# A change to a kernel

A Trainium2 kernel in Tile. Each change is traced through the code before it is run; then its result is given, and at the end why.

## The inputs

From the reference program:

~~~python
D_MODEL = 2048
BATCH = 1
SEQ = 256
DEPTH = 1
MLA_HEADS = 16
MLA_Q_RANK = 512
MLA_KV_RANK = 512
MLA_NOPE = 128
MLA_ROPE = 64
MLA_V = 128
MLA_QK_DIM = MLA_NOPE + MLA_ROPE
ROPE_THETA = 10000.0
FOX_HEADS = 16
FOX_HEAD_DIM = 128
FOX_FORGET_BIAS = 2.0
MLA_WIDTH = MLA_HEADS * MLA_V
FOX_WIDTH = FOX_HEADS * FOX_HEAD_DIM
MIX_WIDTH = MLA_WIDTH + FOX_WIDTH
Q_BLOCK = 128
PEER_HEADS = 8
PEER_QUERY_DIM = 256
PEER_HALF = PEER_QUERY_DIM // 2
PEER_N_KEYS = 128
PEER_N_EXPERTS = PEER_N_KEYS * PEER_N_KEYS
PEER_TOPK = 16
PEER_BLOCK = 128
NORM_EPS = 1e-6
IN_SPLIT_SIZES = (MLA_Q_RANK, MLA_KV_RANK, MLA_ROPE,
                  FOX_WIDTH, FOX_WIDTH, FOX_WIDTH, FOX_HEADS,
                  MLA_WIDTH, FOX_WIDTH)
IN_WIDTH = sum(IN_SPLIT_SIZES)
IN_SPLIT_POINTS = tuple(sum(IN_SPLIT_SIZES[:i + 1]) for i in range(len(IN_SPLIT_SIZES) - 1))
DEPTH_2 = 2
D_MIX = D_MODEL
A_HEADS = 4
A_HEAD_DIM = 128
A_QK_HALF = A_HEAD_DIM // 2
D_A = A_HEADS * A_HEAD_DIM
def setup_inputs(seed=0):
    out = dict(first_inputs(seed))
    for name, value in second_inputs(seed + 1).items():
        if name != "x":
            out[name + "_2"] = value
    return out
def setup_inputs(seed=0):
    import zlib
    import numpy as np
    out = dict(_drawn_inputs(seed))
    spreads = {}
    factors = {'mix_norm_g': 3.51,
     'b_gate': 6.904,
     'mla_q_latent_g': 7.251,
     'mla_kv_latent_g': 6.288,
     'mla_q_norm_g': 7.778,
     'mla_k_norm_g': 7.678,
     'fox_q_norm_g': 5.106,
     'fox_k_norm_g': 5.751,
     'diff_lambda_2': 6.771,
     'diff_head_gain_2': 30.409,
     'conv_b_2': 8.0,
     'conv_ln_g_2': 31.742,
     'conv_ln_b_2': 28.775}
    for name, (base, spread) in spreads.items():
        noise = np.random.default_rng([zlib.crc32(name.encode()), seed]).standard_normal(out[name].shape)
        drawn = base * np.exp(spread * noise) if base else spread * noise
        out[name] = __import__('jax').numpy.asarray(drawn.astype(out[name].dtype))
    for name, factor in factors.items():
        out[name] = (out[name] * factor).astype(out[name].dtype)
    return out
~~~

## The kernel

This version passes the check below. Parts that the changes do not touch are left out, as marked.

~~~python
import math
from contextlib import ExitStack
import numpy as np
import concourse.bass as bass
import concourse.tile as tile
from concourse import mybir
from concourse._compat import with_exitstack
F32 = mybir.dt.float32
F32R = mybir.dt.float32r
BF16 = mybir.dt.bfloat16
I32 = mybir.dt.int32
U32 = mybir.dt.uint32
AF = mybir.ActivationFunctionType
OP = mybir.AluOpType
AX = mybir.AxisListType
P, T, D, TB = 128, 256, 2048, 2
NEG = -1.0e30
PACE = 3.7
QT = 64
ALPHA = 4.0 ** 0.25
TWO_PI = 2.0 * math.pi
SHARED = {"rope": "k2", "pick": "k2", "ti": "k1"}
VEC = {}
# ... lines 24 to 28 left out
NVEC = _n
END = object()
class Task:
    def __init__(self, gen, after, at, apart, lane):
        self.gen, self.after, self.apart, self.lane = gen, [a for a in after if a is not None], apart, lane
        self.due = self.end = at + apart
        self.done = self.started = False
class Tasks:
    def __init__(self, apart, most):
        self.queue, self.apart, self.most, self.tick = [], apart, most, 0
        self.gap, self.free = [0, 0, 0, 0], [0, 0, 0, 0]
    def add(self, gen, after=(), apart=None, lane=0):
        t = Task(gen, list(after), self.tick, self.apart if apart is None else apart, lane)
        self.queue.append(t)
        return t
    def ready(self, t):
        return all(a.done and self.tick >= a.end for a in t.after) and self.tick >= t.due
    def step(self):
        self.tick += 1
        for lane in range(4):
            if self.tick < self.free[lane]:
                continue
            running = sum(t.started for t in self.queue if t.lane == lane)
            for t in self.queue:
                if t.lane != lane or (not t.started and running >= self.most) or not self.ready(t):
                    continue
                t.started = True
                self.free[lane] = max(self.free[lane], self.tick - 1) + self.gap[lane]
                wait = next(t.gen, END)
                if wait is END:
                    t.done, t.end = True, self.tick + t.apart
                    self.queue.remove(t)
                else:
                    t.due = max(t.due, self.tick - 1) + (t.apart if wait is None else wait)
                break
    def flush(self, tasks):
        for t in tasks:
            while not t.done:
                self.step()
class Job:
    def __init__(self, src, mm, pre=None, post=None, need=None, cols=2048, mid=None, by_token=False):
        self.src, self.mm, self.pre, self.post, self.need, self.cols, self.mid = src, mm, pre, post, need, cols, mid
        self.by_token = by_token
@with_exitstack
def hybrid_block_kernel(ctx: ExitStack, tc: tile.TileContext, a: dict, out: bass.AP):
    nc = tc.nc
    V, A, G, PE = nc.vector, nc.scalar, nc.gpsimd, nc.tensor
    const = ctx.enter_context(tc.tile_pool(name="const", bufs=1))
    res = ctx.enter_context(tc.tile_pool(name="res", bufs=1))
    wp = ctx.enter_context(tc.tile_pool(name="wp", bufs=4))
    s4p = ctx.enter_context(tc.tile_pool(name="s4p", bufs=16))
    s2p = ctx.enter_context(tc.tile_pool(name="s2p", bufs=7))
    smp = ctx.enter_context(tc.tile_pool(name="smp", bufs=24))
    accp = ctx.enter_context(tc.tile_pool(name="accp", bufs=4, space=bass.MemoryType.PSUM))
    sidep = ctx.enter_context(tc.tile_pool(name="sidep", bufs=4, space=bass.MemoryType.PSUM))
    dram = ctx.enter_context(tc.tile_pool(name="dram", bufs=1, space=bass.MemoryType.DRAM))
    ctx.enter_context(tc.manual_schedule())
    count = [0]
    def nm(s):
        count[0] += 1
        return f"{s}_{count[0]}"
    def s4(shape, dt=F32):
        return s4p.tile([P] + shape, dt, tag="s4", name=nm("s4"))
    def s2(shape, dt=F32):
        return s2p.tile([P] + shape, dt, tag="s2", name=nm("s2"))
    def small(n):
        t = smp.tile([P, 32], F32, tag="sm", name=nm("sm"))
        return t[:, 0:n]
    def kept(shape, dt=F32, name="kept", p=P):
        if name in SHARED:
            return const.tile([p] + shape, dt, name=nm(name), tag=SHARED[name], bufs=2)
        return const.tile([p] + shape, dt, name=nm(name))
    def acc():
        return accp.tile([P, 512], F32, tag="acc", name=nm("acc"))
    def side():
        return sidep.tile([P, 512], F32, tag="side", name=nm("side"))
    def row_bcast(src, off, n):
        return bass.AP(tensor=src.tensor, offset=src.offset + off, ap=[[0, P], [1, n]])
    X = res.tile([P, TB, D], F32, name="X")
# ... lines 108 to 112 left out
    def warm_up(n):
        ps = side()
        for _ in range(n):
            PE.matmul(ps, lhsT=warm[:, 0:P], rhs=warm, start=True, stop=True)
# ... lines 117 to 124 left out
    def vcol(name, i=0):
        return vec[:, VEC[name] + i:VEC[name] + i + 1]
    def copy_scaled(dst, src, scale):
        A.activation(out=dst, in_=src, func=AF.Copy, scale=scale)
    def rsqrt(src, n, scale, eps, post=1.0, between=()):
# ... lines 130 to 136 left out
        for _ in range(3):
# ... lines 138 to 145 left out
    def split(hi, lo, src):
        A.copy(out=hi, in_=src)
        V.tensor_tensor(out=lo, in0=src, in1=hi.bitcast(F32), op=OP.subtract)
    def split_scaled(hi, lo, src, scale):
        A.activation(out=hi, in_=src, func=AF.Copy, scale=scale)
        V.scalar_tensor_tensor(out=lo, in0=src, scalar=scale, in1=hi.bitcast(F32), op0=OP.mult, op1=OP.subtract)
    def split_rows(hi, lo, src, gain, k):
        for i in range(2):
            A.activation(out=hi[:, i, :], in_=src[:, i, :], func=AF.Copy, scale=vcol(gain, k + i))
        for i in range(2):
            V.scalar_tensor_tensor(out=lo[:, i, :], in0=src[:, i, :], scalar=vcol(gain, k + i),
                                   in1=hi[:, i, :].bitcast(F32), op0=OP.mult, op1=OP.subtract)
    def transposed(src_of, n):
        for c in range(0, n, 2):
            pt = side()
            pv = pt.rearrange("p (c t) -> p c t", c=2)
            for i in range(min(2, n - c)):
                for tb in range(TB):
                    PE.transpose(pv[:, i, tb * P:(tb + 1) * P], src_of(c + i, tb), ident)
            yield pv, c
    XT = {}
    def new_xt():
        XT["h"] = res.tile([P, 16, T], F32R, tag="xh", name=nm("xh"))
        XT["l"] = res.tile([P, 16, T], F32R, tag="xl", name=nm("xl"))
    def xt_chunk(kg, gain):
        xh, xl = XT["h"], XT["l"]
        for pv, c in transposed(lambda c, tb: X[:, tb, (kg * 4 + c) * P:(kg * 4 + c + 1) * P], 4):
            k = kg * 4 + c
            if gain is None:
                split(xh[:, k:k + 2, :], xl[:, k:k + 2, :], pv)
            else:
                split_rows(xh[:, k:k + 2, :], xl[:, k:k + 2, :], pv, gain, k)
    tasks = Tasks(4, 4)
    jobs = []
    def passes(ps, lh, ll, kc, wh, wl, start, stop, tbs, low=None):
        for tb in tbs:
            t = slice(tb * P, (tb + 1) * P)
            if low is not True:
                PE.matmul(ps[tb], lhsT=lh[:, kc, t], rhs=wh, start=start, stop=False)
                PE.matmul(ps[tb], lhsT=lh[:, kc, t], rhs=wl, start=False, stop=False)
            if low is not False:
                PE.matmul(ps[tb], lhsT=ll[:, kc, t], rhs=wh, start=False, stop=stop)
    def block_jobs(srcs, post, get=None, pre=None, need=None, mid=None, first_by_token=False, by_token=False,
                   own=None):
        st = {}
        n = len(srcs)
        for kg, src in enumerate(srcs):
            def mm(c, wh, wl, tbs, low=None, kg=kg):
                lh, ll = own(kg) if own else get() if get else (XT["h"], XT["l"])
                if kg == 0 and c == 0 and tbs[0] == 0 and not low:
                    st["ps"] = [acc(), acc()]
                kc = kg * 4 + c
                passes(st["ps"], lh, ll, c if own else kc, wh, wl, kc == 0, kc == 4 * n - 1, tbs, low)
            def at_end(*tb):
                post(st["ps"], *tb)
            jobs.append(Job(src, mm, pre=(lambda *tb, kg=kg: pre(kg, *tb)) if pre else None,
                            post=at_end if kg == n - 1 else None, need=need if kg == 0 else None,
                            mid=(lambda kg=kg: mid(kg)) if mid else None,
                            by_token=by_token or (first_by_token and kg == 0)))
    def add_jobs(srcs, get, need, first=None, after=None, last_by_token=False):
        for n, src in enumerate(srcs):
# ... lines 207 to 210 left out
                        V.tensor_tensor(out=X[:, tb, c], in0=X[:, tb, c], in1=ps[tb], op=OP.add)
                    else:
                        V.scalar_tensor_tensor(out=X[:, tb, c], in0=X[:, tb, c], scalar=first, in1=ps[tb],
                                               op0=OP.mult, op1=OP.add)
                if after:
                    after(n, *tbs)
            block_jobs([src], post, get=get, need=need, by_token=last_by_token and n == len(srcs) - 1)
    S = {}
    def start(kg):
        if kg == 0:
            new_xt()
            S["xss"] = small(8)
        xt_chunk(kg, "mix")
        if kg > 0:
            start_sums(kg)
    def start_sums(kg):
        junk = s2([512])
        for tb in range(TB):
            A.activation(out=junk, in_=X[:, tb, kg * 512:(kg + 1) * 512], func=AF.Square,
                         accum_out=S["xss"][:, 4 * tb + kg:4 * tb + kg + 1])
    def start_norm():
        rx = kept([TB], name="rx")
        tot = small(2)
        V.tensor_reduce(out=tot, in_=S["xss"].rearrange("p (b i) -> p b i", b=TB), axis=AX.X, op=OP.add)
        V.tensor_copy(out=rx, in_=rsqrt(tot, 2, 1.0 / D, 1e-6))
        S["rx"] = rx
    def rx(tb):
        return S["rx"][:, tb:tb + 1]
    def latent_post(name, gain):
        def post(ps):
            raw = s4([TB, 512])
            sq = s4([TB, 512])
            ss = small(2)
            for tb in range(TB):
                copy_scaled(raw[:, tb], ps[tb], rx(tb))
                A.activation(out=sq[:, tb], in_=ps[tb], func=AF.Square, scale=rx(tb), accum_out=ss[:, tb:tb + 1])
            r = kept([TB], name="rl")
            V.tensor_copy(out=r, in_=rsqrt(ss, 2, 1.0 / 512, 1e-6))
            S[name + "_r"] = r
            h, l = s4([4, T], F32R), s4([4, T], F32R)
            S[name] = (h, l)
            def work():
                for pv, c in transposed(lambda c, tb: raw[:, tb, c * P:(c + 1) * P], 4):
                    split_rows(h[:, c:c + 2, :], l[:, c:c + 2, :], pv, gain, c)
                yield END
            S[name + "_t"] = tasks.add(work())
        return post
    def rope_tables():
        posi = kept([TB], I32, "posi")
        G.dma_start(out=posi, in_=a["pos"])
        fr = s2([32])
        G.dma_start(out=fr, in_=row_bcast(a["freq"], 0, 32))
        gains = s2([2, 64])
        G.dma_start(out=gains.rearrange("p a b -> p (a b)"), in_=row_bcast(a["ropeg"], 0, 128))
        yield
        posf = small(TB)
        V.tensor_copy(out=posf, in_=posi)
        ang, k, r, c = (s2([TB, 32]) for _ in range(4))
        V.tensor_tensor(out=ang, in0=posf[:, :, None].to_broadcast([P, TB, 32]),
                        in1=fr[:, None, :].to_broadcast([P, TB, 32]), op=OP.mult)
        magic = 1.5 * 2.0 ** 23
        V.tensor_scalar(out=k, in0=ang, scalar1=1.0 / TWO_PI, scalar2=magic, op0=OP.mult, op1=OP.add)
        V.tensor_scalar(out=k, in0=k, scalar1=-magic, scalar2=None, op0=OP.add)
        c1 = 6.28125
        c2 = math.floor((TWO_PI - c1) * 2.0 ** 21) / 2.0 ** 21
        c3 = TWO_PI - c1 - c2
        V.scalar_tensor_tensor(out=r, in0=k, scalar=-c1, in1=ang, op0=OP.mult, op1=OP.add)
        V.scalar_tensor_tensor(out=r, in0=k, scalar=-c2, in1=r, op0=OP.mult, op1=OP.add)
        V.scalar_tensor_tensor(out=r, in0=k, scalar=-c3, in1=r, op0=OP.mult, op1=OP.add)
        V.tensor_scalar(out=r, in0=r, scalar1=3.1415925, scalar2=-3.1415925, op0=OP.min, op1=OP.max)
        A.activation(out=c, in_=r, func=AF.Sin, scale=0.5)
        A.activation(out=r, in_=r, func=AF.Sin)
        V.tensor_tensor(out=c, in0=c, in1=c, op=OP.mult)
        V.tensor_scalar(out=c, in0=c, scalar1=-2.0, scalar2=1.0, op0=OP.mult, op1=OP.add)
        tab = kept([2, 4, TB, 32], name="rope")
        for i in range(2):
            for j, (tr, h) in enumerate(((c, 0), (r, 1), (r, 0), (c, 1))):
                V.tensor_tensor(out=tab[:, i, j], in0=tr,
                                in1=gains[:, i, None, h * 32:(h + 1) * 32].to_broadcast([P, TB, 32]), op=OP.mult)
        S["rope"] = tab
        yield END
    def rotate(dst, src, which, nh):
        tab = S["rope"]
        t = s2([TB, nh, 32])
        x1, x2 = src[:, :, :, 0:32], src[:, :, :, 32:64]
        o1, o2 = dst[:, :, :, 0:32], dst[:, :, :, 32:64]
        def tb_(j):
            return tab[:, which, j][:, :, None, :].to_broadcast([P, TB, nh, 32])
        V.tensor_tensor(out=o1, in0=x1, in1=tb_(0), op=OP.mult)
        V.tensor_tensor(out=t, in0=x2, in1=tb_(1), op=OP.mult)
        V.tensor_tensor(out=o1, in0=o1, in1=t, op=OP.subtract)
        V.tensor_tensor(out=o2, in0=x1, in1=tb_(2), op=OP.mult)
        V.tensor_tensor(out=t, in0=x2, in1=tb_(3), op=OP.mult)
        V.tensor_tensor(out=o2, in0=o2, in1=t, op=OP.add)
    def small_job():
        st = {}
        def mm(part, wh, wl, tbs):
            if part == 0:
                st["ps"] = acc()[0:80, 0:T]
            ps = st["ps"]
            for c in range(4):
                kc = part * 4 + c
                h, l = wh[:, c * 80:(c + 1) * 80], wl[:, c * 80:(c + 1) * 80]
                PE.matmul(ps, lhsT=h, rhs=XT["h"][:, kc, :], start=kc == 0, stop=False)
                PE.matmul(ps, lhsT=h, rhs=XT["l"][:, kc, :], start=False, stop=False)
                PE.matmul(ps, lhsT=l, rhs=XT["h"][:, kc, :], start=False, stop=kc == 15)
        def post():
            kT = s2([T])
            A.copy(out=kT[0:80, :], in_=st["ps"])
            kp = kept([TB, 80], name="kp")
            def work():
                pt = side()
                for tb in range(TB):
                    PE.transpose(pt[:, tb * 80:(tb + 1) * 80], kT[0:80, tb * P:(tb + 1) * P], ident[0:80, 0:80])
                for tb in range(TB):
                    copy_scaled(kp[:, tb], pt[:, tb * 80:(tb + 1) * 80], rx(tb))
                yield END
            t = tasks.add(work())
            S["key_t"] = tasks.add(key_work(kp), [S["rope_t"], t])
            S["forget_t"] = tasks.add(forget_work(kp), [t])
        jobs.append(Job(a["wsm"], mm, post=post, cols=1280))
    def key_work(kp):
        ssk = kept([TB], name="ssk")
        sq = s2([TB, 64])
        V.tensor_tensor(out=sq, in0=kp[:, :, 0:64], in1=kp[:, :, 0:64], op=OP.mult)
        V.tensor_reduce(out=ssk, in_=sq, axis=AX.X, op=OP.add)
        kr = kept([TB, 1, 64], name="kr")
        rotate(kr, kp[:, :, None, 0:64], 1, 1)
        S["ssk"], S["kr"] = ssk, kr
        yield END
    def forget_work(kp):
        bf = s2([16])
        G.dma_start(out=bf, in_=row_bcast(a["bforget"], 0, 16))
        tri = s4([TB, T])
        G.dma_start(out=tri.rearrange("p b t -> p (b t)"), in_=a["cst"][:, 256:768])
        z, u, lf = s2([TB, 16]), s2([TB, 16]), s2([TB, 16])
        S["fd"] = dram.tile([16, T], F32, name="fd")
        yield
        V.tensor_tensor(out=z, in0=kp[:, :, 64:80], in1=bf[:, None, :].to_broadcast([P, TB, 16]), op=OP.add)
        A.activation(out=u, in_=z, func=AF.Abs)
        A.activation(out=u, in_=u, func=AF.Exp, scale=-1.0)
        A.activation(out=u, in_=u, func=AF.Ln, bias=1.0)
        V.scalar_tensor_tensor(out=lf, in0=z, scalar=0.0, in1=u, op0=OP.min, op1=OP.subtract)
        yield
        pf = side()[0:16, 0:T]
        for tb in range(TB):
            PE.matmul(pf, lhsT=lf[:, tb], rhs=tri[:, tb, :], start=tb == 0, stop=tb == TB - 1)
        F = s2([T])
        A.activation(out=F[0:16], in_=pf, func=AF.Copy, scale=-1.0)
        G.dma_start(out=S["fd"], in_=F[0:16])
        yield END
    def forget_bias(g):
        f, f0 = s4([4, T]), s2([4, P])
        G.dma_start(out=f.rearrange("p h t -> p (h t)"), in_=row_bcast(S["fd"], 4 * g * T, 4 * T))
        yield 8
        mask = causal[:, None, 0:P].to_broadcast([P, 4, P])
        V.tensor_tensor(out=f0, in0=f[:, :, 0:P], in1=mask, op=OP.add)
        V.tensor_tensor(out=f[:, :, P:T], in0=f[:, :, P:T], in1=mask, op=OP.add)
        S["fbias", g] = (f0, f)
        yield END
    def raw_of(ps, scales=None):
        raw = s4([TB, 512])
        for tb in range(TB):
            if scales is None:
                A.copy(out=raw[:, tb], in_=ps[tb])
            else:
                copy_scaled(raw[:, tb], ps[tb], scales(tb))
        return raw
    def head_sums(raw, nh, w):
        sq = s4([TB, nh, w])
        rv = raw.rearrange("p b (h d) -> p b h d", h=nh)
        A.activation(out=sq, in_=rv, func=AF.Square)
        ss = small(TB * nh)
        V.tensor_reduce(out=ss, in_=sq.rearrange("p b h d -> p (b h) d"), axis=AX.X, op=OP.add)
        return ss
    def scale_heads(raw, r, nh, w):
        rv = raw.rearrange("p b (h d) -> p b h d", h=nh)
        V.tensor_tensor(out=rv, in0=rv,
                        in1=r.rearrange("p (b h) -> p b h", b=TB)[:, :, :, None].to_broadcast([P, TB, nh, w]),
                        op=OP.mult)
    def exchange(src):
        gt = s4([TB, 4, 4, 32])
        mem = dram.tile([P, TB, 4, P], F32, name=nm("xm"))
        for tb in range(TB):
            V.transpose(out=gt[:, tb].rearrange("p q b c -> p b q c"), in_=src[:, tb])
        G.dma_start(out=mem, in_=gt.rearrange("p t q b c -> p t q (b c)"))
        back = src.rearrange("p t (i x) -> p t i x", i=4)
        for q in range(4):
            G.dma_start(out=back[32 * q:32 * q + 32], in_=mem[:, :, q].rearrange("(i r) t x -> r t i x", i=4))
        yield 12
        return back.rearrange("p t i (b c) -> p (t i) b c", b=4), gt.rearrange("p t q b c -> p (t q b c)")
    def by_32(dst):
        return dst.rearrange("p b (g c) -> p g b c", c=32)
    def to_heads(raw, *gains):
        back, free = yield from exchange(raw)
        dsts = [free.rearrange("p (h t) -> p h t", h=4)] + [s4([4, T]) for _ in gains[1:]]
        for dst, gain in zip(dsts, gains):
            copy_scaled(by_32(dst), back, gain)
        return dsts if len(dsts) > 1 else dsts[0]
    def fox_norm(key, raw, gain, post):
        def work():
            ss = head_sums(raw, 4, P)
            yield
            r = rsqrt(ss, 8, 1.0 / P, 1e-6, post)
            scale_heads(raw, r, 4, P)
            yield
            S[key] = yield from to_heads(raw, gain)
            yield END
        return work()
    def softmax_block(sc, b0, b1, sums):
        pr = s2([384])
        mx, nmax = small(2), small(2)
        parts = ((slice(0, 128), b0), (slice(128, 384), b1))
        for i, (c, bias) in enumerate(parts):
            V.tensor_tensor_reduce(out=pr[:, c], in0=sc[:, c], in1=bias, scale=1.0, scalar=-3.0e38, op0=OP.add,
                                   op1=OP.max, accum_out=mx[:, i:i + 1])
        V.tensor_scalar(out=nmax, in0=mx, scalar1=-1.0, scalar2=None, op0=OP.mult)
        for i, (c, bias) in enumerate(parts):
            A.activation(out=pr[:, c], in_=pr[:, c], func=AF.Exp, bias=nmax[:, i:i + 1],
                         accum_out=sums[:, i:i + 1])
        return pr
    def weights_transposed(pr):
        pt = side()
        for i in range(3):
            PE.transpose(pt[:, i * P:(i + 1) * P], pr[:, i * P:(i + 1) * P], ident)
        pts = s2([384])
        V.tensor_copy(out=pts, in_=pt[:, 0:384])
        return pts
    def values(pts, v, h):
        o = side()
        hs = slice(h * P, (h + 1) * P)
        PE.matmul(o[:, 0:128], lhsT=pts[:, 0:128], rhs=v[:, 0, hs], start=True, stop=True)
        PE.matmul(o[:, 128:256], lhsT=pts[:, 128:256], rhs=v[:, 0, hs], start=True, stop=False)
        PE.matmul(o[:, 128:256], lhsT=pts[:, 256:384], rhs=v[:, 1, hs], start=False, stop=True)
        return o
    def attention(parts, b0, b1, v, y, h):
        sc = side()
        qk(sc, parts)
        sums, rs = small(2), small(2)
        pr = softmax_block(sc, b0, b1, sums)
        V.reciprocal(out=rs, in_=sums)
        yield
        pts = weights_transposed(pr)
        yield
        o = values(pts, v, h)
        for tb in range(TB):
            V.tensor_scalar(out=y[:, tb, h * P:(h + 1) * P], in0=o[:, tb * P:(tb + 1) * P], scalar1=rs[:, tb:tb + 1],
                            scalar2=0.5, op0=OP.mult, op1=OP.mult)
        yield END
    def qk(sc, parts):
        for q0, k1, o0 in ((0, P, 0), (P, T, P)):
            for i, (q, k) in enumerate(parts):
                PE.matmul(sc[:, o0:o0 + k1], lhsT=q[:, q0:q0 + P], rhs=k[:, 0:k1], start=i == 0,
                          stop=i == len(parts) - 1)
    def fox_group(g):
        keys = {}
        def post_q(ps):
            raw = raw_of(ps, rx)
            keys["q"] = tasks.add(fox_norm(("fq", g), raw, vcol("fq"), 128 ** -0.5))
        def post_k(ps):
            raw = raw_of(ps, rx)
            keys["k"] = tasks.add(fox_norm(("fk", g), raw, vcol("fk"), 1.0))
            keys["f"] = tasks.add(forget_bias(g), [S["forget_t"]])
        def post_v(ps):
            v = raw_of(ps, rx)
            y = s4([TB, 512])
            S["yf", g] = y
            S["yf_t", g] = []
            def head(h):
                qT, kT = S["fq", g], S["fk", g]
                f0, f = S["fbias", g]
                yield from attention([(qT[:, h], kT[:, h])], f0[:, h], f[:, h], v, y, h)
            for h in range(4):
                S["yf_t", g].append(tasks.add(head(h), [keys["q"], keys["k"], keys["f"]]))
        w = a["win"]
        block_jobs([w[2 + g, k] for k in range(4)], post_q)
        block_jobs([w[6 + g, k] for k in range(4)], post_k)
        block_jobs([w[10 + g, k] for k in range(4)], post_v)
    def rope_q_jobs():
        ssr = kept([TB, 16], name="ssr")
        for b in range(2):
            def post(ps, b=b):
                r = S["cq_r"]
                raw = raw_of(ps, lambda tb: r[:, tb:tb + 1])
                def work():
                    sq = s4([TB, 8, 64])
                    rv = raw.rearrange("p b (h d) -> p b h d", h=8)
                    A.activation(out=sq, in_=rv, func=AF.Square)
                    V.tensor_reduce(out=ssr[:, :, 8 * b:8 * b + 8], in_=sq, axis=AX.X, op=OP.add)
                    yield
                    dst = s4([TB, 8, 64])
                    rotate(dst, rv, 0, 8)
                    S["qrot", b] = dst
                    S["ssr"] = ssr
                    yield END
                S["qrot_t", b] = tasks.add(work(), [S["rope_t"]])
            block_jobs([a["wqr"][b]], post, get=lambda: S["cq"], need=lambda: [S["cq_t"]])
    def mla_group(g):
        keys = {}
        def rope_T(src, apart):
            dst = s4([2, 2, T]) if apart else s2([2, T])
            sv = src.rearrange("p b h d -> p b (h d)")
            for pv, c in transposed(lambda c, tb: sv[:, tb, c * P:(c + 1) * P], 2):
                if not apart:
                    A.copy(out=dst, in_=pv)
                for i in range(2 if apart else 0):
                    copy_scaled(dst[:, :, i], pv, halves[:, i:i + 1])
            return dst
        def post_q(ps):
            r = S["cq_r"]
            raw = raw_of(ps, lambda tb: r[:, tb:tb + 1])
            def work():
                ss = head_sums(raw, 4, P)
                yield
                ssv = ss.rearrange("p (b h) -> p b h", b=TB)
                V.tensor_tensor(out=ssv, in0=ssv, in1=S["ssr"][:, :, 4 * g:4 * g + 4], op=OP.add)
                r = rsqrt(ss, 8, 1.0 / 192, 1e-6, 192 ** -0.5)
                scale_heads(raw, r, 4, P)
                qr = s2([TB, 4, 64])
                V.tensor_tensor(out=qr, in0=S["qrot", g // 2][:, :, 4 * (g % 2):4 * (g % 2) + 4, :],
                                in1=r.rearrange("p (b h) -> p b h", b=TB)[:, :, :, None].to_broadcast([P, TB, 4, 64]),
                                op=OP.mult)
                yield 9
                qr = rope_T(qr, False)
                S["mq", g] = ((yield from to_heads(raw, vcol("mq"))), qr)
                yield END
            keys["q"] = tasks.add(work(), [S["qrot_t", g // 2]])
        def post_k(ps):
            r = S["ckv_r"]
            raw = raw_of(ps, lambda tb: r[:, tb:tb + 1])
            def work():
                ss = head_sums(raw, 4, P)
                yield
                ssv = ss.rearrange("p (b h) -> p b h", b=TB)
                V.tensor_tensor(out=ssv, in0=ssv, in1=S["ssk"][:, :, None].to_broadcast([P, TB, 4]), op=OP.add)
                r = rsqrt(ss, 8, 1.0 / 192, 1e-6)
                scale_heads(raw, r, 4, P)
                kr = s2([TB, 4, 64])
                V.tensor_tensor(out=kr, in0=S["kr"].to_broadcast([P, TB, 4, 64]),
                                in1=r.rearrange("p (b h) -> p b h", b=TB)[:, :, :, None].to_broadcast([P, TB, 4, 64]),
                                op=OP.mult)
                yield 9
                kr = rope_T(kr, True)
                S["mk", g] = ((yield from to_heads(raw, vcol("mk"))), kr)
                yield END
            keys["k"] = tasks.add(work(), [S["key_t"]])
        def post_v(ps):
            r = S["ckv_r"]
            v = raw_of(ps, lambda tb: r[:, tb:tb + 1])
            y = s4([TB, 512])
            S["ym", g] = y
            S["ym_t", g] = []
            def head(h):
                (qT, qr), (kT, kr) = S["mq", g], S["mk", g]
                parts = [(qT[:, h], kT[:, h]), (qr[:, h // 2], kr[:, h // 2, h % 2])]
                yield from attention(parts, causal[:, 0:128], causal[:, 128:384], v, y, h)
            for h in range(4):
                S["ym_t", g].append(tasks.add(head(h), [keys["q"], keys["k"]]))
        block_jobs([a["wqn"][g]], post_q, get=lambda: S["cq"], need=lambda: [S["cq_t"]])
        block_jobs([a["wkn"][g]], post_k, get=lambda: S["ckv"], need=lambda: [S["ckv_t"]])
        block_jobs([a["wv"][g]], post_v, get=lambda: S["ckv"])
    def merged_task(key, m, scale=None):
        def work():
            back, _ = yield from exchange(m)
            h, l = s4([4, T], F32R), s4([4, T], F32R)
            S[key] = (h, l)
            if scale is None:
                split(by_32(h), by_32(l), back)
            else:
                for b in range(4):
                    split_scaled(by_32(h)[:, :, b], by_32(l)[:, :, b], back[:, :, b], scale)
            yield END
        S[key + ("t",)] = tasks.add(work(), apart=7, lane=1)
    def gate_jobs(kind, g):
        b = 14 + g + (4 if kind == "f" else 0)
        st = {}
        def pre(kg):
            if kg == 0:
                st["b"] = s2([512])
                G.dma_start(out=st["b"], in_=row_bcast(a["bgate"], (b - 14) * 512, 512))
        def post(ps):
            z = s4([TB, 512])
            for tb in range(TB):
                V.scalar_tensor_tensor(out=z[:, tb], in0=ps[tb], scalar=rx(tb), in1=st["b"], op0=OP.mult, op1=OP.add)
            A.activation(out=z, in_=z, func=AF.Tanh, scale=0.5)
            tasks.flush(S["y" + kind + "_t", g])
            y = S["y" + kind, g]
            V.scalar_tensor_tensor(out=z, in0=z, scalar=1.0, in1=y, op0=OP.add, op1=OP.mult)
            merged_task(("m" + kind, g), z)
        block_jobs([a["win"][b, k] for k in range(4)], post, pre=pre)
    def out_jobs(kind, g, after=None):
        key = ("m" + kind, g)
        kg = g + (4 if kind == "f" else 0)
        add_jobs([a["wout"][kg, n] for n in range(4)], lambda: S[key], lambda: [S[key + ("t",)]], after=after)
    def start_next(kg):
        if kg == 0:
            start_sums(0)
        if kg < 3:
            start(kg + 1)
        else:
            start_norm()
            S["rope_t"] = tasks.add(rope_tables())
    block_jobs([a["win"][0, k] for k in range(4)], latent_post("cq", "cq"), mid=start_next)
    block_jobs([a["win"][1, k] for k in range(4)], latent_post("ckv", "ckv"))
    small_job()
    fox_group(0)
    rope_q_jobs()
    mla_group(0)
    fox_group(1)
    mla_group(1)
    gate_jobs("m", 0)
    gate_jobs("f", 0)
    fox_group(2)
    out_jobs("m", 0)
    out_jobs("f", 0)
    mla_group(2)
    gate_jobs("m", 1)
    gate_jobs("f", 1)
    out_jobs("m", 1)
    fox_group(3)
    out_jobs("f", 1)
    jobs[-4].pre = lambda: S.update(clear_t=tasks.add(clear_tables(), apart=8, lane=1))
    mla_group(3)
    gate_jobs("m", 2)
    gate_jobs("f", 2)
    out_jobs("m", 2)
    out_jobs("f", 2)
    gate_jobs("m", 3)
    gate_jobs("f", 3)
    def ffn_chunk(n):
        if n == 0:
            new_xt()
            S["fss"] = kept([TB, 4], name="fss")
            S["chunk_t"] = {}
        sq = s2([512])
        for tb in range(TB):
            A.activation(out=sq, in_=X[:, tb, n * 512:(n + 1) * 512], func=AF.Square,
                         accum_out=S["fss"][:, tb, n:n + 1])
        def work():
            xt_chunk(n, "ffn")
            if n == 3:
                rf = kept([TB], name="rf")
                tot = small(TB)
                V.tensor_reduce(out=tot, in_=S["fss"], axis=AX.X, op=OP.add)
                V.tensor_copy(out=rf, in_=rsqrt(tot, 2, 1.0 / D, 1e-6))
                S["rf"] = rf
            yield END
        S["chunk_t"][n] = tasks.add(work(), apart=3, lane=1)
    def need_chunk(kg):
        tasks.flush([S["chunk_t"][kg]])
    def rf(tb):
        return S["rf"][:, tb:tb + 1]
    out_jobs("m", 3)
    out_jobs("f", 3, after=ffn_chunk)
    def keys_load():
        kk = [s4([8, 128]) for _ in range(2)]
        for i in range(2):
            G.dma_start(out=kk[i].rearrange("p a b -> p (a b)"), in_=a["keys"][:, i * 1024:(i + 1) * 1024])
        S["keys"] = kk
    def top8x2(vals, idx, src):
        rest = s2([src.shape[1]])
        V.max(out=vals[:, 0:8], in_=src)
        V.max_index(out=idx[:, 0:8], in_max=vals[:, 0:8], in_values=src)
        V.match_replace(out=rest, in_to_replace=vals[:, 0:8], in_values=src, imm_value=-3.0e38)
        V.max(out=vals[:, 8:16], in_=rest)
        V.max_index(out=idx[:, 8:16], in_max=vals[:, 8:16], in_values=rest)
    def peer_q_jobs():
        S["tv"] = [kept([8, 16], name="tv") for _ in range(TB)]
        S["tp"] = [kept([8, 16], U32, "tp") for _ in range(TB)]
        S["ti"] = [kept([2, 8, 16], name="ti") for _ in range(TB)]
        S["pick"] = [kept([2, 2, 8, 8], name="pick") for _ in range(TB)]
        S["gates_t"] = []
        for b in range(4):
            def post(ps, b=b):
                raw = raw_of(ps, rf)
                sc = s4([TB, 4, 128])
                def work():
                    qT = s4([4, T])
                    for pv, c in transposed(lambda c, tb: raw[:, tb, c * P:(c + 1) * P], 4):
                        A.copy(out=qT[:, c:c + 2, :], in_=pv)
                    yield
                    kk = S["keys"][b // 2]
                    for tb in range(TB):
                        pt = side()
                        for c in range(4):
                            PE.matmul(pt[:, c * P:(c + 1) * P], lhsT=qT[:, c, tb * P:(tb + 1) * P],
                                      rhs=kk[:, 4 * (b % 2) + c, :], start=True, stop=True)
                        A.copy(out=sc[:, tb], in_=pt.rearrange("p (c n) -> p c n", c=4))
                    yield END
                t = tasks.add(work(), apart=3)
                def top(tb, hh):
                    h = 2 * b + hh
                    v1 = small(32).rearrange("p (a b) -> p a b", a=2)
                    iu = small(32).bitcast(U32).rearrange("p (a b) -> p a b", a=2)
                    for half in range(2):
                        top8x2(v1[:, half], iu[:, half], sc[:, tb, 2 * hh + half])
                        if half == 0:
                            yield
                    V.tensor_copy(out=S["ti"][tb][:, :, h, :], in_=iu)
                    yield
                    cand = s2([16, 16])
                    V.tensor_tensor(out=cand, in0=v1[:, 0][:, :, None].to_broadcast([P, 16, 16]),
                                    in1=v1[:, 1][:, None, :].to_broadcast([P, 16, 16]), op=OP.add)
                    top8x2(S["tv"][tb][:, h], S["tp"][tb][:, h], cand.rearrange("p a b -> p (a b)"))
                    yield END
                rs = []
                for tb in range(TB):
                    ts = [tasks.add(top(tb, hh), [t], 1, 2) for hh in range(2)]
                    rs.append(tasks.add(route(tb, b), ts, 1, 2))
                S["gates_t"].append(tasks.add(scatter(b), rs + [S["clear_t"]], 1, 3))
            block_jobs([a["wpq"][b, k] for k in range(4)], post, pre=peer_pace if b == 0 else None)
    def route(tb, b):
        hs = slice(2 * b, 2 * b + 2)
        tv, tp, ti = S["tv"][tb][:, hs], S["tp"][tb][:, hs], S["ti"][tb][:, :, hs]
        pick = S["pick"][tb]
        gp = s2([2, 2, 16])
        gate, place = gp[:, 0], gp[:, 1]
        ab = s2([2, 2, 16], U32)
        V.tensor_tensor(out=gate, in0=tv, in1=tv[:, :, 0:1].to_broadcast([P, 2, 16]), op=OP.subtract)
        V.tensor_scalar(out=ab[:, 0], in0=tp, scalar1=4, scalar2=None, op0=OP.logical_shift_right)
        V.tensor_scalar(out=ab[:, 1], in0=tp, scalar1=15, scalar2=None, op0=OP.bitwise_and)
        A.activation(out=gate, in_=gate, func=AF.Exp)
        abf, ie = s2([2, 2, 16]), s2([2, 2, 16])
        V.tensor_copy(out=abf, in_=ab)
        yield
        sm, rs = small(2), small(2)
        V.tensor_reduce(out=sm, in_=gate, axis=AX.X, op=OP.add)
        V.reciprocal(out=rs, in_=sm)
        V.tensor_tensor(out=gate, in0=gate, in1=rs[:, :, None].to_broadcast([P, 2, 16]), op=OP.mult)
        for i in range(2):
            eq = s2([2, 16, 16])
            V.tensor_tensor(out=eq, in0=abf[:, i][:, :, :, None].to_broadcast([P, 2, 16, 16]),
                            in1=S["iota"][:, None, None, 0:16].to_broadcast([P, 2, 16, 16]), op=OP.is_equal)
            V.tensor_tensor(out=eq, in0=eq, in1=ti[:, i][:, :, None, :].to_broadcast([P, 2, 16, 16]), op=OP.mult)
            V.tensor_reduce(out=ie[:, i], in_=eq, axis=AX.X, op=OP.add)
            yield
        V.scalar_tensor_tensor(out=abf[:, 0], in0=ie[:, 0], scalar=32.0,
                               in1=S["lane"][:, None, :].to_broadcast([P, 2, 16]), op0=OP.mult, op1=OP.add)
        V.scalar_tensor_tensor(out=place, in0=ie[:, 1], scalar=float(P * QT), in1=abf[:, 0], op0=OP.mult, op1=OP.add)
        for to in range(2):
            for half in range(2):
                dst = pick[half * QT:(half + 1) * QT, to, :, hs]
                rows, ks = slice(to * QT, (to + 1) * QT), slice(8 * half, 8 * half + 8)
                V.tensor_copy(out=dst[:, 0], in_=gate[rows, :, ks])
                V.tensor_copy(out=dst[:, 1].bitcast(U32), in_=place[rows, :, ks])
        yield END
    def scatter(b):
        for h in (2 * b, 2 * b + 1):
            for k in range(8):
                for q, gd in enumerate(S["gd"]):
                    pick = S["pick"][q // 2][:, q % 2]
                    G.indirect_dma_start(
                        out=gd.rearrange("p i (n o) -> (p i n) o", o=1),
# ... lines 764 to 767 left out
    def clear_tables():
        S["gd"] = [dram.tile([P, 2, P * 32], F32, name=f"gd{q}") for q in range(T // QT)]
        for i in range(4):
            for gd in S["gd"]:
                nc.sync.dma_start(out=gd[:, i // 2, i % 2 * 2048:(i % 2 + 1) * 2048].rearrange("p (a b) -> p a b", a=8),
                                  in_=warm.bitcast(F32)[:, None, :].to_broadcast([P, 8, 256]))
                yield
        yield END
    def expert_in_jobs(g):
        def post(ps):
            ga = s4([TB, 512])
            for tb in range(TB):
                A.activation(out=ga[:, tb], in_=ps[tb], func=AF.Gelu, scale=rf(tb))
            gt = s4([TB, 4, 4, 32])
            S["ad", g] = dram.tile([P, TB, 4, P], F32, name=f"ad{g}")
            def work():
                for tb in range(TB):
                    V.transpose(out=gt[:, tb].rearrange("p q b c -> p b q c"), in_=ga[:, tb])
                    yield
                G.dma_start(out=S["ad", g], in_=gt.rearrange("p t q b c -> p t q (b c)"))
                yield END
            tasks.add(work(), (), 1)
        block_jobs([a["ut"][g, k] for k in range(4)], post)
    def weights_load(g):
        tasks.flush(S["gates_t"])
        aT, gg = s4([TB, 4, 4 * 32]), s4([T // QT, 2, 4 * 32])
        for q in range(4):
            G.dma_start(out=aT[32 * q:32 * q + 32],
                        in_=S["ad", g][:, :, q].rearrange("(i r) t x -> r t i x", i=4))
        for q, gd in enumerate(S["gd"]):
            G.dma_start(out=gg[:, q], in_=gd[:, :, g * 4 * 32:(g + 1) * 4 * 32])
        S["loaded", g] = (aT, gg)
    def weigh(g):
        def work():
            aT, gg = S["loaded", g]
            h, l = s4([4, T], F32R), s4([4, T], F32R)
            av = aT.rearrange("p t i x -> p (t i x)")
            V.tensor_tensor(out=av, in0=av, in1=gg.rearrange("p q i x -> p (q i x)"), op=OP.mult)
            hv, lv = (x.rearrange("p b (g c) -> p g b c", c=32) for x in (h, l))
            split(hv, lv, aT.rearrange("p t i (b c) -> p (t i) b c", b=4))
            S["W", g] = (h, l)
            yield END
        S["W_t", g] = tasks.add(work(), (), 1, 1)
    def expert_out_jobs(pair, after=None):
        gs = (2 * pair, 2 * pair + 1)
        n0 = len(jobs)
        for n in range(4):
            def post(ps, n=n):
                c = slice(n * 512, (n + 1) * 512)
                for tb in range(TB):
                    V.tensor_tensor(out=X[:, tb, c], in0=X[:, tb, c], in1=ps[tb], op=OP.add)
                if after:
                    after(n)
            block_jobs([a["pv"][g, n] for g in gs], post, own=lambda kg: S["W", gs[kg]],
                       need=lambda: [S["W_t", g] for g in gs])
        def prepare(at, pair):
            for i, g in enumerate((2 * pair, 2 * pair + 1)):
                jobs[at + i].pre = lambda g=g: weights_load(g)
                jobs[at + 3 + 2 * i].pre = lambda g=g: weigh(g)
# ... lines 827 to 830 left out
    def peer_pace(kg):
        if kg == 0:
            peer_start()
            tasks.gap[2], tasks.gap[3] = PACE, 6
        need_chunk(kg)
    peer_q_jobs()
    first_peer = len(jobs)
    def peer_start():
        iota, lane = kept([16], name="iota"), kept([16], name="lane")
        for dst, step, mul in ((iota, 1, 0), (lane, 0, 1)):
            G.iota(dst, pattern=[[step, 16]], base=0, channel_multiplier=mul,
                   allow_small_or_imprecise_dtypes=True)
        for i in range(1, 4):
            rows = slice(32 * i, 32 * i + 32)
            V.tensor_scalar(out=lane[rows], in0=lane[rows], scalar1=float(P * 32 * (i % 2) - 32 * i), scalar2=None,
                            op0=OP.add)
        S["iota"], S["lane"] = iota, lane
    for g in range(32):
        expert_in_jobs(g)
    jobs[first_peer - 12].pre = keys_load
    def x_chunk(n):
        if n == 0:
            new_xt()
            S["chunk_t"] = {}
        def work():
            xt_chunk(n, None)
            yield END
        S["chunk_t"][n] = tasks.add(work(), apart=3, lane=1)
    for pair in range(16):
        expert_out_jobs(pair, after=x_chunk if pair == 15 else None)
    def bias_tables():
# ... lines 862 to 869 left out
        scr = dram.tile([12, P * 384], F32, name="skew")
# ... lines 871 to 913 left out
    def lam_init(layer):
        return 0.8 - 0.6 * math.exp(-0.3 * layer)
    def head_bias(h):
        bt = S["bias"][h // 4][:, h % 4]
        return bt[:, 128:256], bt
    def layer(ly):
        w = a["w2"]
        L = {}
        def heads_post(name, *gains):
            def post(ps):
                raw = raw_of(ps)
                def work():
                    L[name] = yield from to_heads(raw, *gains)
                    yield END
                L[name + "_t"] = tasks.add(work(), apart=11)
            return post
        def silu_gate(ps, y, key, scale, tag):
            th = s4([TB, 512])
            for tb in range(TB):
                A.activation(out=th[:, tb], in_=ps[tb], func=AF.Tanh, scale=0.5)
                V.scalar_tensor_tensor(out=th[:, tb], in0=th[:, tb], scalar=1.0, in1=ps[tb], op0=OP.add, op1=OP.mult)
            tasks.flush(L[tag + "_t"])
            V.tensor_tensor(out=th, in0=th, in1=y(), op=OP.mult)
            merged_task((key, ly), th, scale)
        def diff_post(ps):
            v = raw_of(ps)
# ... lines 940 to 967 left out
            def norm():
                ss = head_sums(y, 4, P)
                yield
                r = rsqrt(ss, 8, 1.0 / P, 1e-5)
                scale_heads(y, r, 4, P)
                yield END
# ... lines 974 to 998 left out
        def conv_u(ps):
            L["cu"] = raw_of(ps)
        def conv_glu(ps):
# ... lines 1002 to 1007 left out
            for pad in pads:
                V.memset(pad[:, :, 0:30], 0.0)
            def work():
                for pv, c in transposed(lambda c, tb: u[:, tb, c * P:(c + 1) * P], 4):
                    A.activation(out=pads[c // 2][:, :, 30:286], in_=pv, func=AF.Copy, scale=0.5)
                yield
                cv = s4([4, T])
                for c in range(4):
                    pad = pads[c // 2][:, c % 2]
                    def tapw(k):
                        return vcol("dw", (ly * 4 + c) * 31 + k)
                    V.tensor_scalar(out=cv[:, c], in0=pad[:, 0:T], scalar1=tapw(0),
                                    scalar2=vcol("cb", ly * 4 + c), op0=OP.mult, op1=OP.add)
                    for k in range(1, 31):
                        V.scalar_tensor_tensor(out=cv[:, c], in0=pad[:, k:k + T], scalar=tapw(k), in1=cv[:, c],
                                               op0=OP.mult, op1=OP.add)
                        if k % 2 == 0:
                            yield 2.5
                yield
                hn = s4([TB, 512])
                st = small(24)
                sv = st.rearrange("p (b s) -> p b s", b=TB)
                for tb in range(TB):
                    pt = side()
                    for c in range(4):
                        PE.transpose(pt[:, c * P:(c + 1) * P], cv[:, c, tb * P:(tb + 1) * P], ident)
                    V.bn_stats(out=sv[:, tb, 0:6], in_=pt)
                    V.bn_aggr(out=sv[:, tb, 6:8], in_=sv[:, tb, 0:6])
                    A.copy(out=hn[:, tb], in_=pt)
                yield
                r = rsqrt(sv[:, :, 7], 2, 1.0, 1e-5)
                for tb in range(TB):
                    V.tensor_scalar(out=hn[:, tb], in0=hn[:, tb], scalar1=sv[:, tb, 6:7], scalar2=r[:, tb:tb + 1],
                                    op0=OP.subtract, op1=OP.mult)
                yield
                h, l = s4([4, T], F32R), s4([4, T], F32R)
                for pv, c in transposed(lambda c, tb: hn[:, tb, c * P:(c + 1) * P], 4):
                    z, th = s2([2, T]), s2([2, T])
                    for i in range(2):
                        j = ly * 4 + c + i
                        V.tensor_scalar(out=z[:, i], in0=pv[:, i], scalar1=vcol("cg", j), scalar2=vcol("cbeta", j),
                                        op0=OP.mult, op1=OP.add)
                    A.activation(out=th, in_=z, func=AF.Tanh, scale=0.5)
                    V.scalar_tensor_tensor(out=th, in0=th, scalar=1.0, in1=z, op0=OP.add, op1=OP.mult)
                    A.activation(out=h[:, c:c + 2], in_=th, func=AF.Copy, scale=0.5)
                    V.scalar_tensor_tensor(out=l[:, c:c + 2], in0=th, scalar=0.5, in1=h[:, c:c + 2].bitcast(F32),
                                           op0=OP.mult, op1=OP.subtract)
                L["cT"] = (h, l)
                yield END
            L["conv_t"] = tasks.add(work(), lane=2)
        def pw_post(ps):
            L["yc"] = raw_of(ps, lambda tb: 0.5)
            L["c_t"] = []
# ... lines 1061 to 1069 left out
        def blk(i, post, pre=None, first_by_token=False):
            block_jobs([w[ly, i, k] for k in range(4)], post, pre=pre, first_by_token=first_by_token)
# ... lines 1072 to 1085 left out
        blk(14, lambda ps: silu_gate(ps, lambda: L["yc"], "oc", None, "c"))
        def outs(kg, key, first=None, after=None):
            add_jobs([a["wo2"][ly, kg, n] for n in range(4)], lambda: S[key, ly], lambda: [S[key, ly, "t"]],
                     first=first, after=after, last_by_token=after is not None)
        outs(0, "oa", first=ALPHA)
# ... lines 1091 to 1109 left out
    def cols(n):
        return slice(n * 512, (n + 1) * 512)
    def centred(n, tb):
        xc = X[:, tb, cols(n)]
        V.scalar_tensor_tensor(out=xc, in0=xc, scalar=S["ln"][:, tb, 0:1], in1=S["gb", n][:, 0], op0=OP.subtract,
                               op1=OP.mult)
    def scaled(n, tb):
        xc = X[:, tb, cols(n)]
        V.scalar_tensor_tensor(out=xc, in0=xc, scalar=S["lnr", tb], in1=S["gb", n][:, 1], op0=OP.mult, op1=OP.add)
    def scaled_beside(n, tb):
        xc = X[:, tb, cols(n)]
        A.activation(out=xc, in_=xc, func=AF.Copy, scale=S["lnr", tb])
        G.tensor_tensor(out=xc, in0=xc, in1=S["gb", n][:, 1], op=OP.add)
# ... lines 1123 to 1134 left out
    def xt_block(tb):
        pt = side()
        pv = pt.rearrange("p (c t) -> p c t", c=4)
        for c in range(4):
            PE.transpose(pv[:, c, :], X[:, tb, c * P:(c + 1) * P], ident)
        h, l = (XT[k][:, 0:4, tb * P:(tb + 1) * P] for k in "hl")
        A.copy(out=h, in_=pv)
        return lambda: V.tensor_tensor(out=l, in0=pv, in1=h.bitcast(F32), op=OP.subtract)
    def norm_first(tb):
        S["rstd"] = rstd(tb)
        next(S["rstd"])
        if tb == 0:
            next(S["rstd"])
            centred(0, 0)
            next(S["rstd"])
            scaled(0, 0)
    def norm_chunk(n):
        for tb in range(TB):
            centred(n, tb)
        for tb in range(TB):
            scaled(n, tb)
# ... lines 1156 to 1173 left out
    def store(n, tb):
        nc.sync.dma_start(out=out[tb * P:(tb + 1) * P, cols(n)], in_=X[:, tb, cols(n)])
# ... lines 1176 to 1201 left out
    AHEAD, PIECES = 4, 7
    raws, parts = {}, {}
    def load(i, cuts=1):
        if i < len(jobs):
            n = jobs[i].cols // cuts
            raws[i] = wp.tile([P, 2048], F32, tag="raw", name=nm("raw"), bufs=AHEAD)
            for c in range(0, jobs[i].cols, n):
                nc.sync.dma_start(out=raws[i][:, c:c + n], in_=jobs[i].src[:, c:c + n])
    def convert(piece):
        i, q = divmod(piece, 4)
        if i < len(jobs):
            c = jobs[i].cols // 4
            h = wp.tile([P, 512], F32R, tag="hi", name=nm("hi"), bufs=PIECES + 1)
            l = wp.tile([P, 512], F32R, tag="lo", name=nm("lo"), bufs=PIECES + 1)
# ... lines 1216 to 1220 left out
    def load_x(n):
        c = slice(n * 512, (n + 1) * 512)
        nc.sync.dma_start(out=X[:, :, c], in_=a["x"][:, c].rearrange("(b p) d -> p b d", p=P))
# ... lines 1224 to 1234 left out
    def convert_to(n):
        while made[0] < n:
            convert(made[0])
            made[0] += 1
# ... lines 1239 to 1271 left out
def _tiles(w):
    k, n = w.shape
    return np.ascontiguousarray(
        w.reshape(k // 512, 4, P, n // 512, 512).transpose(3, 0, 2, 1, 4)).reshape(n // 512, k // 512, P, 2048)
def _rows(w):
    return np.ascontiguousarray(_tiles(w).swapaxes(0, 1))
def _columns(v):
    v = np.asarray(v)
    return np.ascontiguousarray(v.reshape(-1, P).T)
# ... lines 1281 to 1345 left out
def kernel(**inputs):
    import concourse.bacc as bacc
    from concourse.bass_utils import run_bass_kernel_spmd
    arr = _layout(inputs)
    nc = bacc.Bacc("TRN2", target_bir_lowering=False, num_devices=1)
    aps = {k: nc.dram_tensor(f"in_{k}_dram", v.shape, mybir.dt.from_np(v.dtype), kind="ExternalInput").ap()
           for k, v in arr.items()}
    out = nc.dram_tensor("out_0_dram", (T, D), F32, kind="ExternalOutput").ap()
# ... lines 1354 to 1358 left out
~~~

## The check

Each version is built for the chip and then run in the instruction-level simulator with its race detector on. The run must end, and the outputs must be finite and agree with the reference within bounds. A version can fail by a data race, a semaphore race, a deadlock, NaN or inf, wrong values, a read of memory that it has not written, or a refusal by the build. The simulator fills memory that was never written with NaN and refuses most reads of bytes that still belong to an earlier tile. Tile gives a tile its slot at its first write; tiles of one tag take their slots in the order in which the code first writes them, while other ready work may be reordered; a deadlock over slots is found when the kernel is built. The race detector takes semaphore waits and drains, with what follows from them, as order. Queue order serves between TensorE's matmuls and transposes, except in the row-tile case below; on another engine it does not order a compute instruction's write after an earlier compute instruction's read, whatever the distance. It also counts as data races, when nothing orders them, two engines on one PSUM bank and 32-partition quadrant, reads included; two matmuls from different row tiles of one tiling mode into one bank and quadrant; and two Pool instructions in which different Q7 cores both read or both write the same 16 partitions, the cores being counted from each operand's start partition. A wait on an engine's compute instruction covers its earlier compute instructions. Most reads of SBUF or PSUM bytes last written under another tensor's name are refused, padding included.

## Change 1, to the kernel above

~~~diff
--- before.py
+++ after.py
@@ -388,8 +388,8 @@
         V.tensor_tensor(out=rv, in0=rv,
                         in1=r.rearrange("p (b h) -> p b h", b=TB)[:, :, :, None].to_broadcast([P, TB, nh, w]),
                         op=OP.mult)
-    def exchange(src):
-        gt = s4([TB, 4, 4, 32])
+    def exchange(src, gt):
+        gt = gt.rearrange("p h t -> p (h t)").rearrange("p (t q b c) -> p t q b c", t=TB, q=4, b=4)
         mem = dram.tile([P, TB, 4, P], F32, name=nm("xm"))
         for tb in range(TB):
             V.transpose(out=gt[:, tb].rearrange("p q b c -> p b q c"), in_=src[:, tb])
@@ -398,12 +398,12 @@
         for q in range(4):
             G.dma_start(out=back[32 * q:32 * q + 32], in_=mem[:, :, q].rearrange("(i r) t x -> r t i x", i=4))
         yield 12
-        return back.rearrange("p t i (b c) -> p (t i) b c", b=4), gt.rearrange("p t q b c -> p (t q b c)")
+        return back.rearrange("p t i (b c) -> p (t i) b c", b=4)
     def by_32(dst):
         return dst.rearrange("p b (g c) -> p g b c", c=32)
     def to_heads(raw, *gains):
-        back, free = yield from exchange(raw)
-        dsts = [free.rearrange("p (h t) -> p h t", h=4)] + [s4([4, T]) for _ in gains[1:]]
+        dsts = [s4([4, T]) for _ in gains]
+        back = yield from exchange(raw, dsts[0])
         for dst, gain in zip(dsts, gains):
             copy_scaled(by_32(dst), back, gain)
         return dsts if len(dsts) > 1 else dsts[0]
@@ -571,8 +571,9 @@
         block_jobs([a["wv"][g]], post_v, get=lambda: S["ckv"])
     def merged_task(key, m, scale=None):
         def work():
-            back, _ = yield from exchange(m)
-            h, l = s4([4, T], F32R), s4([4, T], F32R)
+            h = s4([4, T], F32R)
+            back = yield from exchange(m, h.bitcast(F32))
+            l = s4([4, T], F32R)
             S[key] = (h, l)
             if scale is None:
                 split(by_32(h), by_32(l), back)
@@ -580,7 +581,7 @@
                 for b in range(4):
                     split_scaled(by_32(h)[:, :, b], by_32(l)[:, :, b], back[:, :, b], scale)
             yield END
-        S[key + ("t",)] = tasks.add(work(), apart=7, lane=1)
+        S[key + ("t",)] = tasks.add(work(), apart=2, lane=1)
     def gate_jobs(kind, g):
         b = 14 + g + (4 if kind == "f" else 0)
         st = {}
~~~

### Trace

**Step 1. The diff in order.**
- `exchange(src, gt)`: the staging buffer is now an argument, viewed as `p t q b c`; the `s4` allocation inside is gone, and only `back` is returned.
- `to_heads`: all `dsts` are made first, and `dsts[0]` is the staging buffer.
- `merged_task.work`: `h` (F32R, tag `s4`) is made first and lent as `h.bitcast(F32)`; `l` is made after the exchange.
- `merged_task`: `apart=7` becomes `apart=2`, lane 1.
- Touched: tag `s4` (16 slots of 4 KiB), the DRAM tile `xm`, task order. No PSUM bank and no hand-written semaphore is involved.

**Step 2. Shapes of the view.** `gt.rearrange("p h t -> p (h t)")` joins 4 × 256 = 1024 contiguous elements. The second rearrange has t=2, q=4, b=4, hence c = 1024/32 = 32. That is the old `[TB, 4, 4, 32]`. For tb=0 the transposes write elements 0 to 511, for tb=1 elements 512 to 1023. The store `gt.rearrange("p t q b c -> p t q (b c)")` covers the same 1024 elements against `[P, 2, 4, 128]`. The four loads into `back` (q=0 rows 0 to 31, through q=3 rows 96 to 127) are unchanged. Nothing is misplaced.

**Step 3. Does `to_heads` change at all?** Before, `free` was the `gt` tile reshaped to `p (h t)` with h=4, used as `dsts[0]`. Now `dsts[0]` is a `[4, T]` tile viewed as `gt`. Its first write is still the first `V.transpose`. For extra gains, `s4([4, T])` is called earlier, but a slot is taken at the first write, and that write is still `copy_scaled(by_32(dst), back, gain)` after the yield. Slot order and lifetimes are therefore those of the old code. The caller shapes printed, `yield from to_heads(raw, gain)`, the ones with `vcol("mq")` and `vcol("mk")`, and `to_heads(raw, *gains)`, fit.

**Step 4. Are the bytes of `h` overwritten too early?** The chain in `merged_task` is: VectorE transposes `m` into `h`; a GpSimd DMA reads `h` into `mem`; four DMAs read `mem` back into `m`; then ScalarE writes `by_32(h)` and VectorE reads `h.bitcast(F32)`. The question is whether ScalarE may overwrite `h` while the store DMA still reads it. The store and the ScalarE write name the same tile, so Tile records the write-after-read and waits on the DMA. Moreover, the ScalarE input `back` comes from DMAs that read `mem`, which depends on that store. The Trainium skill's DMA page says that only the completion semaphore gives such order, and Tile supplies these waits from the recorded accesses. The order is held twice.

**Step 5. Does the later read see a full rewrite?** `by_32(h)` is `p b (g c) -> p g b c`, with g=8, b=4, c=32: all 1024 elements. With `scale` given, the loop `for b in range(4)` writes 256 elements each: b=0, then the middle ones, then b=3, together 1024. So no transposed raw value survives in `h` when the out matmuls read `lhsT=lh[:, kc, t]`. `l` is likewise written in full before it is read. No NaN arises.

**Step 6. Operand legality.** Is a F32 write into an F32R tile acceptable? `V.transpose` has F32 in and, through the bitcast, F32 out, so no dtype change. The DMA has F32 on both sides, so no cast is asked of GpSimd's queue. The bitcast already appears as `hi.bitcast(F32)` on reads. The final producer of what the matmul reads remains `A.copy(out=hi, ...)` or `A.activation(out=hi, ...)` with F32R output. Whether the builder also inspects overwritten earlier writers of an F32R tile is not printed, and the Trainium skill does not say. This remains a residue of doubt.

**Step 7. Slots.** Per merge, the old code took `gt` for one step, whose last reader was the store, then `h` and `l` 12 ticks later. The new code holds `h` across the 12 ticks. So the total number of tiles falls by one, but the live count during the wait rises by one, and everything starts 5 ticks earlier. Could that pass 16 and deadlock?

Assume four ticks a job (the driving loop is left out). First trip, at `gate_jobs("m", 0)` post, counting only these: cq and ckv pairs 4, `qrot` of b=1 1, `yf0`, `ym0`, `yf1` 3, and MLA group 1's raw q, raw k, two head tiles, the rope tile and v 6; `z` makes 15. After the merge multiplies, `ym0` goes: 14. At +2 `h` makes 15 of these. Then the raw tiles of q and k go before `l` arrives at +14.

Middle trip, the post of `gate_jobs("f", 0)`: 4 + 1 + `yf0`, `yf1` 2 + four of MLA group 1 + the first merge's `h`, `l` 2 = 13, with `z` 14; `yf0` goes, `h` makes 14; `ym1`, first written by a head's third step, makes 15. The heads then release four.

In the later blocks of `fox_group(2)` the two merges have finished in either version, so the peak there (about 16, with `y` taking a slot only when a head writes it) is set by completed pairs, not by the wait.

Last trip, `gate_jobs("m", 3)` and `"f"`: the latents and keys are dead, so there is ample room.

**Step 8. Correction to the last step's scope.** That count leaves out the second layer, where `silu_gate` calls `merged_task((key, ly), th, scale)` four times per `layer` call. The blocks' order and parts of `diff_post`, `dil_post`, `conv_glu` and `head` are left out, so its total cannot be formed. The shape of the change is the same: one more tile for 12 ticks, while `th` stays live either way.

**Step 9. Timing of `apart=2`.** In `Task`, `due = at + apart`: the exchange may be emitted 2 ticks after the post. `m` is fully written before `merged_task` is called, in `gate_jobs` and in `silu_gate`. The explicit `yield 12` is unaffected, and `END` sets `end = tick + 2`; `need` names the task, and `S[key]` is set before `END`. An out job that flushes its need finds it done. Lane 1 also carries `clear_tables` and the chunk tasks; changed interleaving alters emission order only, and the data order comes from Tile.

**Step 10. Neighbours and the removed tile.** The removed `gt` in merges had no reader outside `exchange`; the old second result was discarded as `_`. No instruction is added, so VectorE's transposes keep their kind of neighbours, with SBUF operands starting at partition 0.

**Step 11. Weighing.** The riskiest new access is ScalarE's write of `by_32(h)` over bytes that the store DMA reads; it is closed by the same tile name and by `back`, which comes from `mem` after that store. Less closed are slot pressure in the second layer, which would show as a deadlock in the build, and a builder rule on F32R producers. Neither is shown by a printed line. The forecast is a pass.

Verdict before the run: it passes the check (chance of passing: 70 in 100).

### Result

The version deadlocked.

~~~text
DeadlockException: Deadlock detected!
Tile s4_736_3045 (needed by I-3047, InstStreamTranspose from kernel.py::395) is waiting for a slot of tag 's4' of pool 's4p' (bufs=16); all of that tag's slots are held by s4_102_469, s4_103_470, s4_160_716, s4_161_717, s4_321_1428, s4_438_1838, s4_601_2518, s4_605_2531, s4_606_2534, s4_623_2602, s4_640_2670, s4_656_2738, s4_687_2862, s4_719_2975, s4_721_2983, s4_727_3012.
Tile raw_758_3117 (needed by I-3118, InstDMACopy from kernel.py::1210) is waiting for a slot of tag 'raw' of pool 'wp' (bufs=4); all of that tag's slots are held by raw_678_2816, raw_691_2875, raw_714_2951, raw_732_3029.
If the tiles on a line above must be live at the same time, raise bufs= for their tag or give some of them another tag.
  line 1355, in kernel: with tile.TileContext(nc) as tc:
~~~

## Why change 1 failed

Another version passed the same check. Against the failing version:

~~~diff
--- before.py
+++ after.py
@@ -388,13 +388,13 @@
         V.tensor_tensor(out=rv, in0=rv,
                         in1=r.rearrange("p (b h) -> p b h", b=TB)[:, :, :, None].to_broadcast([P, TB, nh, w]),
                         op=OP.mult)
-    def exchange(src, gt):
-        gt = gt.rearrange("p h t -> p (h t)").rearrange("p (t q b c) -> p t q b c", t=TB, q=4, b=4)
+    def exchange(src):
+        gt = s4([TB, 4, 4, 32])
         mem = dram.tile([P, TB, 4, P], F32, name=nm("xm"))
         for tb in range(TB):
             V.transpose(out=gt[:, tb].rearrange("p q b c -> p b q c"), in_=src[:, tb])
         G.dma_start(out=mem, in_=gt.rearrange("p t q b c -> p t q (b c)"))
-        back = src.rearrange("p t (i x) -> p t i x", i=4)
+        back = gt.rearrange("p t i b c -> p t i (b c)")
         for q in range(4):
             G.dma_start(out=back[32 * q:32 * q + 32], in_=mem[:, :, q].rearrange("(i r) t x -> r t i x", i=4))
         yield 12
@@ -402,8 +402,8 @@
     def by_32(dst):
         return dst.rearrange("p b (g c) -> p g b c", c=32)
     def to_heads(raw, *gains):
+        back = yield from exchange(raw)
         dsts = [s4([4, T]) for _ in gains]
-        back = yield from exchange(raw, dsts[0])
         for dst, gain in zip(dsts, gains):
             copy_scaled(by_32(dst), back, gain)
         return dsts if len(dsts) > 1 else dsts[0]
@@ -571,9 +571,8 @@
         block_jobs([a["wv"][g]], post_v, get=lambda: S["ckv"])
     def merged_task(key, m, scale=None):
         def work():
-            h = s4([4, T], F32R)
-            back = yield from exchange(m, h.bitcast(F32))
-            l = s4([4, T], F32R)
+            back = yield from exchange(m)
+            h, l = s4([4, T], F32R), s4([4, T], F32R)
             S[key] = (h, l)
             if scale is None:
                 split(by_32(h), by_32(l), back)
~~~

The message rules the case: tag `s4` has 16 slots, all 16 are held, and I-3047, a transpose in `exchange`, needs one more.

The change makes the staging buffer the later result: `back = yield from exchange(m, h.bitcast(F32))`. `back` stays a view of `src`. During `yield 12` a merge therefore holds both `m` and `h`. Before, `gt` died once its store had read it, and `h` came after the wait, so only `m` was held. `apart=2` also starts the merge five ticks sooner, while other tiles are likely still live. The holders are likely released only by instructions that depend on the stalled work. The load waiting for tag `raw` is a second wait. The message does not say whether the wanted tile is a merge's `h` or a `dsts[0]`, nor who holds most slots.

The repair makes `gt` anew and sets `back = gt.rearrange(...)`. `src` can go after the transposes, so one tile is held in the wait, in `to_heads` too, and results are made after it. This cures the shortage and lets `apart=2` stay. It also holds one tile fewer in each wait of `to_heads` than the first kernel did, so it does not show whether `apart=2` alone, with the old `exchange`, would fail. Restoring only `merged_task`'s order was not run.

On a chip. The build stops while the instructions are being ordered, so no program exists and nothing reaches a chip.

The trace in hindsight. Step 7 asked the right question: "Could that pass 16 and deadlock?" It then closed it on an assumed pace ("Assume four ticks a job") and a count of 15. For `fox_group(2)` it wrote a peak of "about 16", which is the limit itself, and dismissed it with "set by completed pairs, not by the wait", listing no tiles there. The printed code shows that four latent tiles, `qrot`, open `y` tiles and merged pairs are long-lived, while each `exchange` holds its `src` as well. With no proven spare slot, one more tile per merge could not be closed.

Step 8 moved the doubt to the second layer. The held s4_102_469, s4_103_470, s4_160_716 and s4_161_717 are likely the latents' `h, l` pairs, which places the stop in the first layer, whose blocks are printed. Step 11 then kept slot pressure open for the second layer alone and called it not shown by a printed line, though step 7's own extra tile stood in the printed first layer. The F32R doubt in step 6 played no part in the message.

To carry over. When a change lets a result tile serve as staging before a wait, count both it and the source as live through that wait, and list every holder of the tag where the pool is nearly full. A peak of "about" the slot count is not closed.
